# A change to a kernel

A Trainium2 kernel in raw Bass for eight cores. Each change is traced through the code before it is run; then its result is given, and at the end why.

## The inputs

From the reference program:

~~~python
D_MODEL = 1024
BATCH = 8
SEQ = 2048
DEPTH = 2
GRID_W = 64
ROPE_THETA = 10000.0
EPS = 1e-6
Q_BLOCK = 128
A_HEADS = 8
A_KV_HEADS = 2
A_HEAD_DIM = 64
B_HEADS = 8
B_NOPE_DIM = 64
B_ROPE_DIM = 32
B_V_DIM = 64
B_Q_RANK = 256
B_KV_RANK = 256
C_HEADS = 4
C_DK = 128
C_DV = 128
C_GATE_RANK = 16
C_TAU = 16.0
C_CHUNK = 64
N_BRANCH = 3
D_FF = 2816
N_EXPERTS = 8
TOP_K = 2
D_FF_EXPERT = 3584
N_DENSE = (DEPTH + 1) // 2
N_MOE = DEPTH // 2
IN_SIZES = (A_HEADS * A_HEAD_DIM, A_KV_HEADS * A_HEAD_DIM, A_KV_HEADS * A_HEAD_DIM,
            B_Q_RANK, B_KV_RANK, B_ROPE_DIM,
            C_HEADS * C_DK, C_HEADS * C_DK, C_HEADS * C_DV, C_HEADS * C_DV, C_GATE_RANK, C_GATE_RANK,
            N_BRANCH * D_MODEL)
IN_WIDTH = sum(IN_SIZES)
kernel_name = 'hybrid_gated_gqa_mla_gla_moe_encoder'
def setup_inputs(seed: int = 0) -> dict:
    key = jax.random.key(seed)
    keys = jax.random.split(key, 28)
    def nrm(i, shape, scale):
        return scale * jax.random.normal(keys[i], shape, dtype=jnp.float32)
    def gain(i, shape):
        return 1.0 + nrm(i, shape, 0.01)
    return {
        'x': nrm(0, (BATCH, SEQ, D_MODEL), 1.0),
        'w_in': nrm(1, (DEPTH, D_MODEL, IN_WIDTH), D_MODEL ** -0.5),
        'b_gate': nrm(2, (DEPTH, N_BRANCH * D_MODEL), 0.02),
        'g_mix': gain(3, (DEPTH, D_MODEL)),
        'g_a_q': gain(4, (DEPTH, A_HEAD_DIM)),
        'g_a_k': gain(5, (DEPTH, A_HEAD_DIM)),
        'g_b_q': gain(6, (DEPTH, B_Q_RANK)),
        'w_b_q_up': nrm(7, (DEPTH, B_Q_RANK, B_HEADS * (B_NOPE_DIM + B_ROPE_DIM)), B_Q_RANK ** -0.5),
        'g_b_kv': gain(8, (DEPTH, B_KV_RANK)),
        'w_b_kv_up': nrm(9, (DEPTH, B_KV_RANK, B_HEADS * (B_NOPE_DIM + B_V_DIM)), B_KV_RANK ** -0.5),
        'w_c_af_up': nrm(10, (DEPTH, C_GATE_RANK, C_HEADS * C_DK), C_GATE_RANK ** -0.5),
        'b_c_af': nrm(11, (DEPTH, C_HEADS * C_DK), 0.1),
        'w_c_ab_up': nrm(12, (DEPTH, C_GATE_RANK, C_HEADS * C_DK), C_GATE_RANK ** -0.5),
        'b_c_ab': nrm(13, (DEPTH, C_HEADS * C_DK), 0.1),
        'g_c_out': gain(14, (DEPTH, C_DV)),
        'w_pa': nrm(15, (DEPTH, A_HEADS * A_HEAD_DIM, D_MODEL), (A_HEADS * A_HEAD_DIM) ** -0.5),
        'w_pb': nrm(16, (DEPTH, B_HEADS * B_V_DIM, D_MODEL), (B_HEADS * B_V_DIM) ** -0.5),
        'w_pc': nrm(17, (DEPTH, C_HEADS * C_DV, D_MODEL), (C_HEADS * C_DV) ** -0.5),
        'w_out': nrm(18, (DEPTH, D_MODEL, D_MODEL), D_MODEL ** -0.5),
        'g_ffn': gain(19, (DEPTH, D_MODEL)),
        'w_ff_gate': nrm(20, (N_DENSE, D_MODEL, D_FF), D_MODEL ** -0.5),
        'w_ff_up': nrm(21, (N_DENSE, D_MODEL, D_FF), D_MODEL ** -0.5),
        'w_ff_down': nrm(22, (N_DENSE, D_FF, D_MODEL), D_FF ** -0.5),
        'w_router': nrm(23, (N_MOE, D_MODEL, N_EXPERTS), D_MODEL ** -0.5),
        'w_e_gate': nrm(24, (N_MOE, N_EXPERTS, D_MODEL, D_FF_EXPERT), D_MODEL ** -0.5),
        'w_e_up': nrm(25, (N_MOE, N_EXPERTS, D_MODEL, D_FF_EXPERT), D_MODEL ** -0.5),
        'w_e_down': nrm(26, (N_MOE, N_EXPERTS, D_FF_EXPERT, D_MODEL), D_FF_EXPERT ** -0.5),
        'g_final': gain(27, (D_MODEL,)),
    }
~~~

## The kernel

This version passes the check below. Parts that the changes do not touch are left out, as marked.

~~~python
import numpy as np
import concourse.bass as bass
import concourse.mybir as mybir
from concourse.bass_utils import run_bass_kernel_spmd
from contextlib import ExitStack
F32 = mybir.dt.float32
BF16 = mybir.dt.bfloat16
AF = mybir.ActivationFunctionType
ALU = mybir.AluOpType
AX = mybir.AxisListType
T = 2048
D = 1024
NT = 16
# ... lines 14 to 16 left out
NEXP = 8
DFFE = 3584
EPS = 1e-6
ENGS = ("sp", "act", "dve", "pool", "pe")
SEM_EPOCH = 30000
CAP = 608
CAPT = (CAP + 127) // 128
SLOTS = 2048
I32 = mybir.dt.int32
class Gauge:
# ... lines 27 to 31 left out
    def see(self, *aps):
        for a in aps:
            if isinstance(a, bass.AP):
                self.names.add(a.tensor.name)
        return self
    def ew(self, out, *aps, extra=0.0):
        a, b = {"act": (0.19, 0.00081), "dve": (0.16, 0.00104), "pool": (0.2, 0.0021)}.get(self.eng, (0.1, 0.001))
        n = max([x.free_size() for x in (out,) + aps if isinstance(x, bass.AP)])
        self.t += a + b * n + extra
# ... lines 41 to 51 left out
    def copy(self, out=None, in_=None):
        return self.ew(out, in_)
    def tensor_copy(self, out=None, in_=None):
        return self.ew(out, in_)
    def tensor_tensor(self, out=None, in0=None, in1=None, op=None):
        return self.ew(out, in0, in1)
    def scalar_tensor_tensor(self, out=None, in0=None, scalar=None, in1=None, op0=None, op1=None):
        return self.ew(out, in0, in1, scalar)
    def tensor_scalar(self, out=None, in0=None, scalar1=None, scalar2=None, op0=None, op1=None):
        return self.ew(out, in0, scalar1, scalar2)
    def tensor_reduce(self, out=None, in_=None, axis=None, op=None):
        return self.ew(out, in_)
    def memset(self, out, value):
        return self.ew(out)
    def reciprocal(self, out=None, in_=None):
        return self.ew(out, in_, extra=0.0054 * out.free_size())
    def dma_start(self, out=None, in_=None):
# ... lines 69 to 75 stand in the diff
    def nop(self):
        self.t += 0.05
        return self
HOP = 0.1
DMA_LAT = 2.2
DMA_KB_US = 330.0
AHEAD = 0.25
class Sched:
    def __init__(self, nc, es):
        self.nc = nc
        self.es = es
        self.ops = []
        self.last_writer = {}
# ... lines 89 to 92 left out
        self.tiles = {}
        self.top = (nc.sbuf_base + 63) // 64 * 64
        self.uid = 0
    def alloc(self, stack, name, shape, dt):
        off = self.top
        t, self.top = self.alloc_at(name, shape, dt, off)
        def free():
            self.top = off
        stack.callback(free)
        return t
    def arena(self, off):
        at = [off]
        def tile(name, shape, dt):
            t, at[0] = self.alloc_at(name, shape, dt, at[0])
            return t
        tile.at = at
        return tile
    def alloc_at(self, name, shape, dt, off):
# ... lines 111 to 115 left out
        before = set()
        for o in self.tiles.values():
            if o["lo"] < off + size and off < o["hi"]:
                before |= o["ops"]
                before |= o["before"]
        inner = set()
        for i in before:
            inner |= self.ops[i]["deps"]
        self.tiles[t.name] = dict(lo=off, hi=off + size, ops=set(), before=frozenset(before - inner))
        for n in [n for n, o in self.tiles.items() if n != t.name and off <= o["lo"] and o["hi"] <= off + size]:
            del self.tiles[n]
        return t, off + size
    def op(self, eng, fn, reads=(), writes=(), dma=None, dma_batch=False, extra=()):
        deps = set(extra)
        for k in reads:
            w = self.last_writer.get(k)
            if w is not None:
                deps.add(w)
            if isinstance(k, tuple) and k and k[0] == "ps":
                for r in self.readers.get(k, ()):
                    if self.ops[r]["eng"] != eng:
                        deps.add(r)
        for k in writes:
            w = self.last_writer.get(k)
            if w is not None:
                deps.add(w)
            for r in self.readers.get(k, ()):
                deps.add(r)
        idx = len(self.ops)
        g = Gauge(eng)
        if fn is not None:
            fn(g)
        for n in g.names:
            o = self.tiles.get(n)
            if o is not None:
                deps |= o["before"]
                o["ops"].add(idx)
        o = dict(eng=eng, fn=fn, deps=deps, dma=dma, needed=False, idx=idx, t=g.t, kb=g.kb, prio=float(idx), after=None)
        if dma is not None:
            d = self.dma_sems.setdefault(dma, dict(total=0, batch=dma_batch))
            d["total"] += 16
            o["dma_val"] = d["total"]
            o["after"] = self.dma_last.get(dma)
            self.dma_last[dma] = idx
        self.ops.append(o)
        self.eng_ops[eng].append(idx)
        for k in reads:
            self.readers.setdefault(k, []).append(idx)
        for k in writes:
            self.last_writer[k] = idx
            self.readers[k] = []
        return idx
# ... lines 168 to 172 left out
    def cond_section(self, flag_ap, flag_key, sub):
        ex = frozenset(self.sinks())
# ... lines 175 to 177 left out
    def spread(self, cuts):
        lo, hi = cuts[0], cuts[-1]
        for a, b in zip(cuts, cuts[1:]):
            total = sum(self.ops[i]["t"] for i in range(a, b)) or 1.0
            done = 0.0
# ... lines 183 to 293 left out
            d = self.dma_sems[o["dma"]]
# ... lines 295 to 299 left out
    def waits_for(self, eng, dset, wm):
# ... lines 301 to 313 left out
    def run(self, ename, eng, final_waits=()):
        wm = {}
        for idx in self.eng_ops[ename]:
            o = self.ops[idx]
            self.waits_for(eng, o["deps"], wm)
            if "cond" in o:
                flag_ap, sub, ex = o["cond"]
                v = eng.value_load(flag_ap)
                with eng.If(v > 0):
                    self.waits_for(eng, ex, dict(wm))
# ... lines 324 to 329 left out
                ins.then_inc(self.dsem[o["dma"]], 16)
# ... lines 331 to 333 left out
        self.wm = wm
# ... lines 335 to 337 left out
    def finish(self, eng):
        self.waits_for(eng, self.last, dict(self.wm))
    def emit(self, final_waits=(), subs=()):
# ... lines 341 to 349 left out
        block.sync(lambda e: self.run("sp", e, final_waits))
# ... lines 351 to 365 left out
def rope_tables():
    GRID_W = 64
    rows = T // GRID_W
    row = np.repeat(np.arange(rows, dtype=np.float32), GRID_W)
    col = np.tile(np.arange(GRID_W, dtype=np.float32), rows)
    def tabs(rot_dim):
# ... lines 372 to 375 left out
        half = rot_dim // 2
# ... lines 377 to 389 left out
def consts_pack():
    c = {}
    c["ident"] = np.eye(128, dtype=np.float32)
    blk = np.zeros((128, 128), np.float32)
# ... lines 394 to 404 left out
    c["trib"] = (same & (s[:, None] >= s[None, :])).astype(np.float32)
    c["sut"] = (s[:, None] < s[None, :]).astype(np.float32)
    names = CONST_NAMES
    return np.ascontiguousarray(np.stack([c[n] for n in names], 1)), names
# ... lines 409 to 411 left out
def pack_inputs(inp):
    out = {}
    cst, _ = consts_pack()
    out["cst"] = cst
    cosA, sinA, tabB = rope_tables()
    out["ropeA"] = np.ascontiguousarray(np.stack([cosA, sinA], 1))
    out["ropeB"] = tabB
    pk96 = rope_partner_cols(32)
    for l in range(DEPTH):
        w_in = np.asarray(inp["w_in"][l])
        vec = np.zeros((128, NVEC), np.float32)
        vec[:, V_GMIX:V_GMIX + 8] = np.asarray(inp["g_mix"][l]).reshape(8, 128).T
        vec[:, V_GFFN:V_GFFN + 8] = np.asarray(inp["g_ffn"][l]).reshape(8, 128).T
        vec[:, V_GAQ] = np.tile(np.asarray(inp["g_a_q"][l]), 2)
        vec[:, V_GAK] = np.tile(np.asarray(inp["g_a_k"][l]), 2)
        vec[:, V_GBQ:V_GBQ + 2] = np.asarray(inp["g_b_q"][l]).reshape(2, 128).T
        vec[:, V_GBKV:V_GBKV + 2] = np.asarray(inp["g_b_kv"][l]).reshape(2, 128).T
        vec[:, V_GCO] = np.asarray(inp["g_c_out"][l])
        vec[:, V_BG:V_BG + 24] = np.asarray(inp["b_gate"][l]).reshape(24, 128).T
        out[f"vec{l}"] = vec
        out[f"wA{l}"] = lhsT(w_in, np.concatenate([O_AK + np.arange(128), O_AV + np.arange(128), O_AQ + np.arange(512)]))
        z64 = np.zeros((128, 8, 64), np.float32)
        kr = lhsT(w_in, O_BKR + np.arange(32))
        krp = lhsT(w_in, O_BKR + pk96)
        out[f"wB1{l}"] = np.ascontiguousarray(np.concatenate(
            [lhsT(w_in, O_BCQ + np.arange(256)), lhsT(w_in, O_BCKV + np.arange(256)), z64, kr, krp], axis=2))
        wq = np.asarray(inp["w_b_q_up"][l])
        wq_l = np.stack([lhsT(wq, h * 96 + np.concatenate([np.arange(96), 64 + pk96])) for h in range(8)], 2)
        wkv = np.asarray(inp["w_b_kv_up"][l])
        wk_l = np.stack([lhsT(wkv, h * 128 + np.arange(64)) for h in range(8)], 2)
        wv_l = np.stack([lhsT(wkv, h * 128 + 64 + np.arange(64)) for h in range(8)], 2)
        out[f"wB2{l}"] = np.ascontiguousarray(np.concatenate(
            [wq_l.reshape(128, -1), wk_l.reshape(128, -1), wv_l.reshape(128, -1)], axis=1))
        wc = []
        for h in range(4):
            sl = np.arange(h * 128, (h + 1) * 128)
            a = np.stack([lhsT(w_in, O_CQ + sl), lhsT(w_in, O_CK + sl), lhsT(w_in, O_CG + sl)], 2)
            b = lhsT(w_in, O_CV + sl)
            wc.append(np.concatenate([a.reshape(128, -1), b.reshape(128, -1)], 1))
        out[f"wC{l}"] = np.ascontiguousarray(np.stack(wc, 0))
        z16 = np.zeros((128, 8, 16), np.float32)
        out[f"wCg{l}"] = np.ascontiguousarray(np.concatenate(
            [lhsT(w_in, O_CAF + np.arange(16)), z16, lhsT(w_in, O_CAB + np.arange(16)), z16], 2))
        up = np.zeros((128, 4, 2, 128), np.float32)
# ... lines 456 to 463 left out
        out[f"wCup{l}"] = np.ascontiguousarray(up.reshape(128, -1))
        wps = [np.asarray(inp[n][l]) for n in ("w_pa", "w_pb", "w_pc")]
        wm = []
        for j in range(8):
            cj = np.arange(j * 128, (j + 1) * 128)
            for br in range(3):
                a = lhsT(wps[br], cj).reshape(128, -1)
                gts = lhsT(w_in, O_GATE + br * 1024 + cj).reshape(128, -1)
                wm.append(np.concatenate([a, gts], 1))
        out[f"wM{l}"] = np.ascontiguousarray(np.stack(wm, 0))
        wo = np.asarray(inp["w_out"][l])
        out[f"wO{l}"] = lhsT(wo, None)
    def gu_pack(wg, wu):
        blocks = []
        for g in range(wg.shape[1] // 256):
            parts = []
            for w in (wg, wu):
                parts.append(np.stack([lhsT(w, np.arange((2 * g + c) * 128, (2 * g + c + 1) * 128)) for c in range(2)], 1).reshape(128, -1))
            blocks.append(np.concatenate(parts, 1))
        return np.stack(blocks, 0)
    out["wF"] = np.ascontiguousarray(gu_pack(np.asarray(inp["w_ff_gate"][0]), np.asarray(inp["w_ff_up"][0])))
    out["wFd"] = np.ascontiguousarray(np.asarray(inp["w_ff_down"][0]).reshape(11, 2, 128, 1024).transpose(0, 2, 1, 3))
    out["wE"] = np.ascontiguousarray(np.concatenate(
        [gu_pack(np.asarray(inp["w_e_gate"][0][e]), np.asarray(inp["w_e_up"][0][e])) for e in range(NEXP)], 0))
    out["wEd"] = np.ascontiguousarray(np.asarray(inp["w_e_down"][0]).reshape(NEXP, 7, 4, 128, 2, 512).transpose(0, 4, 1, 3, 2, 5).reshape(NEXP, 2, 7, 128, 2048))
    out["wR"] = lhsT(np.asarray(inp["w_router"][0]), None)
    gains = [np.asarray(inp["g_mix"][0]), np.asarray(inp["g_ffn"][0]), np.asarray(inp["g_mix"][1]), np.asarray(inp["g_ffn"][1]), np.asarray(inp["g_final"])]
# ... lines 491 to 502 stand in the diff
    pass
def build_program(shapes):
    nc = bass.Bass("TRN2", target_bir_lowering=False)
    dr = {}
    for name, shp in shapes.items():
        dr[name] = nc.dram_tensor(name, list(shp), F32, kind="ExternalInput").ap()
# ... lines 509 to 519 stand in the diff
        sbt = S.alloc
        P = lambda name, shape, dt=F32: sbt(es, name, shape, dt)
        psall = es.enter_context(nc.psum_tensor("ps", [128, 4096], F32))
        ps = [psall[:, i * 512:(i + 1) * 512] for i in range(8)]
        rr = {}
        def psb(pool, banks):
            i = rr.get(pool, 0)
            rr[pool] = i + 1
            b = banks[i % len(banks)]
            return ps[b], ("ps", b)
        ALLB = [0, 1, 2, 3, 4, 5, 6, 7]
        PJ = [0, 1, 2, 3]
# ... lines 532 to 534 left out
        ssq = P("ssq", [128, NT])
# ... lines 536 to 544 left out
        CI = {n: i for i, n in enumerate(CONST_NAMES)}
# ... lines 546 to 548 left out
        cload("sp", cst[:], dr["cst"][:, :, :], "cst")
        for l in range(DEPTH):
            cload("sp", vec[l][:], dr[f"vec{l}"][:, :], ("vec", l))
# ... lines 552 to 558 left out
        rtm = sbt(hs, "rtm", [128, 4 * NT], F32)
        meta = sbt(hs, "meta", [128, NT, 2, 4], I32)
        cload("sp", rtm[:], dr["rtm"][:, :], "rtm")
        S.op("dve", lambda e: e.memset(meta[:], 0), writes=["meta"])
        S.op("dve", lambda e: e.tensor_copy(out=meta[:, :, :, 0:2], in_=rtm[:].rearrange("p (t q f) -> p t q f", t=NT, q=2)),
             reads=["rtm", "meta"], writes=["meta"])
        hT = sbt(hs, "hT", [128, 8, T], BF16)
# ... lines 566 to 575 left out
        def TT(tt):
            return slice(tt * 128, (tt + 1) * 128)
        def h_reads(tb):
            return [("hT", tt) for tt in range(4 * tb, 4 * tb + 4)]
        def load_gain(tile, i):
            C.gain = g = tile("gain", [128, D], F32)
            S.op("sp", lambda e: e.dma_start(out=g[:], in_=dr["gains"][i]), writes=["gain"], dma="gain")
        def token_rms(xt, xkey, tt):
            sq = C.sq[tt % 2]
            S.op("act", lambda e: e.activation(out=sq[:], in_=xt, func=AF.Square, accum_out=ssq[:, tt:tt + 1]),
                 reads=xkey if isinstance(xkey, list) else [xkey], writes=[("sq", tt % 2), ("ssq", tt)])
            S.op("act", lambda e: e.activation(out=ssq[:, tt:tt + 1], in_=ssq[:, tt:tt + 1], func=AF.Ln, bias=epsb[:, 0:1], scale=1.0 / D),
# ... lines 588 to 590 left out
        def token_scale(out, okey, xt, xkey, tt):
            g = C.gain
            S.op("dve", lambda e: e.scalar_tensor_tensor(out=out, in0=xt, scalar=ssq[:, tt:tt + 1], in1=g[:], op0=ALU.mult, op1=ALU.mult),
                 reads=(xkey if isinstance(xkey, list) else [xkey]) + [("ssq", tt), "gain"], writes=okey if isinstance(okey, list) else [okey])
        def to_hT(hb, hkey, tt, banks):
            p, pk = psb("tr", banks)
            pb = p.bitcast(BF16)
            def fn(e):
                ins = None
                for c in range(8):
                    ins = e.transpose(pb[:, TT(c)], hb[:, TT(c)], cstb[:, CI["ident"], :])
                return ins
            S.op("pe", fn, reads=[hkey, "cstb"], writes=[pk])
            S.op("act", lambda e: e.copy(out=hT[:, :, TT(tt)], in_=pb.rearrange("p (c t) -> p c t", c=8)), reads=[pk], writes=[("hT", tt)])
        def residual_begin(src, nbuf=4):
            C.xsrc = src
            for tt in range(nbuf - 1):
                residual_load(tt)
        def residual_load(tt):
            if tt < NT:
                s = tt % 4
                S.op("sp", lambda e, src=C.xsrc, xt=C.xr[s]: e.dma_start(out=xt[:], in_=dr[src][TT(tt), :]), reads=[("dram", C.xsrc, tt)],
                     writes=[("xr", s)], dma=f"xr{s}")
        def residual_add(po, pks, tt, dst):
            s = tt % 4
# ... lines 616 to 622 stand in the diff
        with ExitStack() as ph:
            load_gain(lambda *a: sbt(ph, *a), 0)
            C.sq = [sbt(ph, "sq", [128, D], BF16) for _ in range(2)]
            C.xr = [sbt(ph, "xr", [128, D], F32) for _ in range(4)]
            hb = [sbt(ph, "hb", [128, D], BF16) for _ in range(2)]
            mt0 = sbt(ph, "mt0", [128, 128, 4], I32)
            S.op("dve", lambda e: e.memset(mt0[:], 0), writes=["mt0"])
            spare = sbt(ph, "spare", [128, 128], F32)
            S.op("sp", lambda e: e.dma_start(out=spare[:], in_=dr["spare"][:, :]), writes=["spare"], dma="spare")
            S.op("dve", lambda e: e.tensor_copy(out=mt0[:, :, 1:2], in_=spare[:].unsqueeze(2)), reads=["spare", "mt0"], writes=["mt0"])
            residual_begin("x")
            for tt in range(NT):
                residual_load(tt + 3)
                xt, xkey = C.xr[tt % 4], ("xr", tt % 4)
                token_rms(xt[:], xkey, tt)
                token_scale(hb[tt % 2][:], ("hb", tt % 2), xt[:], xkey, tt)
                to_hT(hb[tt % 2], ("hb", tt % 2), tt, ALLB)
            S.op("sp", lambda e: e.dma_start(out=dr["mt"].rearrange("(p a) f -> p a f", p=128), in_=mt0[:]), reads=["mt0"], writes=["mt"], dma="mt0")
        for l in range(DEPTH):
            with ExitStack() as mixph:
                C.yT = [sbt(mixph, f"y{b}T", [128, 4, T], BF16) for b in range(3)]
# ... lines 644 to 656 left out
        S.emit(final_waits=[("sp", n) for n in S.dma_sems if n.startswith("yout")], subs=[sub])
    return nc
def attn_block(C, scale, k_ap, kkey, q, qkey, v_ap, vkey, PT, pk, middle=None):
    S, ps = C.S, C.ps
    acc, acck = ps[4], ("ps", 4)
    for kp in range(NT // 2):
# ... lines 663 to 671 left out
        def av(e, kp=kp, p_i=p_i):
            e.matmul(acc[:], v_ap(2 * kp), PT[p_i][:, 0:512], start=(kp == 0), stop=False)
            return e.matmul(acc[:], v_ap(2 * kp + 1), PT[p_i][:, 512:1024], start=False, stop=(kp == NT // 2 - 1))
# ... lines 675 to 680 left out
def attn_pair(C, par, num, den, nm, out, okey):
    S, acc, acck = C.S, C.ps[4], ("ps", 4)
    vr = slice(par * 64, par * 64 + 64)
    sr = slice((1 - par) * 64, (1 - par) * 64 + 64)
    S.op("dve", lambda e: e.tensor_copy(out=den[vr, :], in_=acc[sr, :]), reads=[acck], writes=[("den" + nm, par)])
    S.op("dve", lambda e: e.tensor_copy(out=num[vr, :], in_=acc[vr, :]), reads=[acck], writes=[("num" + nm, par)])
    if par == 1:
        dk = [("den" + nm, 0), ("den" + nm, 1)]
        S.op("dve", lambda e: e.reciprocal(out=den[:], in_=den[:]), reads=dk, writes=dk)
        S.op("pool", lambda e: e.tensor_tensor(out=out, in0=num[:], in1=den[:], op=ALU.mult),
             reads=dk + [("num" + nm, 0), ("num" + nm, 1)], writes=[okey])
# ... lines 692 to 694 left out
def mixer_A(C, l):
    S, dr, hT, vec, cstb, psb, sbt = C.S, C.dr, C.hT, C.vec, C.cstb, C.psb, C.sbt
    CI, TB, epsb = C.CI, C.TB, C.epsb
    yaT = C.yT[0]
    with ExitStack() as ph:
        C.abase = S.top
        wkv = sbt(ph, "wAkv", [128, 8, 256], BF16)
        wq = sbt(ph, "wAq", [128, 8, 256], BF16)
        kz = [[sbt(ph, "kz", [128, T], BF16) for _ in range(2)] for _ in range(2)]
        V = sbt(ph, "Va", [128, NT, 2, 192], BF16)
# ... lines 705 to 714 left out
        C.pt_rr = [0, 0]
        blk = cstb[:, CI["blk64"], :]
# ... lines 717 to 720 left out
        def norm_rope(w, wkey, tb, gcol):
            S.op("sp", lambda e: e.dma_start(out=rope[:], in_=dr["ropeA"][:, :, TB(tb)]), writes=["ropeA"], dma="ropeA")
            p1, p1k = one_bank(C)
# ... lines 724 to 726 left out
            p2, p2k = one_bank(C)
# ... lines 728 to 775 left out
def mixer_B(C, l):
    S, dr, hT, vec, psb, sbt = C.S, C.dr, C.hT, C.vec, C.psb, C.sbt
    TB, epsb, ones256 = C.TB, C.epsb, C.ones256
    ybT = C.yT[1]
    PJ = C.PJ
    with ExitStack() as ph:
# ... lines 782 to 788 left out
        with ExitStack() as ph1:
# ... lines 790 to 795 left out
            for tb in range(NB):
                for which in range(2):
# ... lines 798 to 800 left out
                    for c in range(2):
                        p1, p1k = psb("pj", PJ)
# ... lines 803 to 809 left out
                    p2, p2k = psb("pj", PJ)
# ... lines 811 to 817 left out
                    for c in range(2):
                        p1, p1k, si = pp[c]
# ... lines 820 to 831 left out
        over = S.arena(first)
# ... lines 833 to 838 left out
        C.pt_rr = [0, 0]
# ... lines 840 to 880 left out
def mixer_C(C, l, ph):
    S, nc, dr, hT, vec, cst, cstb, sbt, ps = C.S, C.nc, C.dr, C.hT, C.vec, C.cst, C.cstb, C.sbt, C.ps
# ... lines 883 to 920 left out
    for h in range(4):
# ... lines 922 to 924 left out
        for gi in range(NB):
# ... lines 926 to 940 left out
        def prologue(d, gi, pb_, part):
# ... lines 942 to 954 left out
            if part == 1:
# ... lines 956 to 967 left out
                col = 63 if d == 0 else 0
# ... lines 969 to 981 left out
            if part == 2:
                for ch_ in range(2):
                    rmask = cst[:, CI["trif"], 63:64] if ch_ == 0 else cst[:, CI["trib"], 64:65]
                    src = ps[5].bitcast(BF16)[:, 0:512]
                    dst = kd[ch_][:].rearrange("p a b -> p (a b)")
# ... lines 987 to 1002 left out
        def chain(d, gi, pb_, first, after_tile=None):
# ... lines 1004 to 1009 left out
            tiles = list(range(gi * 4, gi * 4 + 4))
            ob = 6
            po, pok = ps[ob], ("ps", ob)
# ... lines 1013 to 1055 left out
        for k_, (d, gi, first) in enumerate(steps):
            if k_ + 1 < len(steps):
                nd, ngi, npb = steps[k_ + 1][0], steps[k_ + 1][1], (k_ + 1) % 2
                prologue(nd, ngi, npb, 0)
                chain(d, gi, k_ % 2, first, after_tile=lambda ti, nd=nd, ngi=ngi, npb=npb: prologue(nd, ngi, npb, ti + 1) if ti < 3 else None)
            else:
                chain(d, gi, k_ % 2, first)
        for gi in range(NB):
            S.op("act", lambda e, gi=gi: e.activation(out=sqo, in_=oT[:, TB(gi)], func=AF.Square), reads=[("oT", gi)], writes=["sp"])
            C.mm(ps[5][:], [(ones128[:], sqo)], reads=["ones128", "sp"], writes=[("ps", 5)])
            S.op("act", lambda e: e.activation(out=rso[:], in_=ps[5][:], func=AF.Ln, bias=epsb[:, 0:1], scale=1.0), reads=[("ps", 5), "eps"], writes=["eb"])
            S.op("act", lambda e: e.activation(out=rso[:], in_=rso[:], func=AF.Exp, scale=-0.5), reads=["eb"], writes=["eb"])
            C.mm(ps[6][:], [(wl[:, k, 2, :], hT[:, k, TB(gi)]) for k in range(8)], reads=["wCh"] + C.h_reads(gi), writes=[("ps", 6)])
            S.op("act", lambda e: e.activation(out=sgo, in_=ps[6][:], func=AF.Silu), reads=[("ps", 6)], writes=["eg"])
            S.op("dve", lambda e, gi=gi: e.scalar_tensor_tensor(out=oT[:, TB(gi)], in0=oT[:, TB(gi)], scalar=vec[l][:, V_GCO:V_GCO + 1], in1=rso[:],
                                                             op0=ALU.mult, op1=ALU.mult), reads=[("oT", gi), "eb", ("vec", l)], writes=[("oT", gi)])
            S.op("dve", lambda e, gi=gi, h=h: e.tensor_tensor(out=ycT[:, h, TB(gi)], in0=oT[:, TB(gi)], in1=sgo, op=ALU.mult),
                 reads=[("oT", gi), "eg"], writes=[("y2T", h, gi)])
def merge_out(C, l):
    S, dr, hT, vec, sbt, psb, TB = C.S, C.dr, C.hT, C.vec, C.sbt, C.psb, C.TB
    yT = C.yT
    low, high = S.arena(S.top), S.arena(C.abase)
    mT = low("mT", [128, 8, T], BF16)
    C.wbase = low.at[0]
# ... lines 1080 to 1083 left out
    wm = [high("wm", [128, 1536], BF16) for _ in range(3)]
    wo = high("wo", [128, 8, D], BF16)
    C.sq = [high("sq", [128, D], BF16) for _ in range(2)]
    C.xr = [high("xr", [128, D], F32) for _ in range(4)]
    C.load_gain(high, 2 * l + 1)
    if True:
        if True:
            ykeys = [[k_ for k_ in S.last_writer if isinstance(k_, tuple) and k_[0] == f"y{br}T"] for br in range(3)]
            pi = 0
            si = 0
            def piece_dma(n):
                S.op("pool", lambda e, n=n: e.dma_start(out=wm[n % 3][:], in_=dr[f"wM{l}"][n]),
                     writes=[("wm", n % 3)], dma=f"wm{n % 3}")
# ... lines 1097 to 1099 left out
            for j in range(8):
                for br in range(3):
                    w_i = pi % 3
                    pi += 1
                    wp = wm[w_i][:, 0:512].rearrange("p (k m) -> p k m", k=4)
                    wgt = wm[w_i][:, 512:1536].rearrange("p (k m) -> p k m", k=8)
                    bcol = V_BG + br * 8 + j
                    for tb in range(NB):
                        pg, pgk = psb("mg", [0, 1, 2, 3])
                        C.mm(pg[:], [(wgt[:, k, :], hT[:, k, TB(tb)]) for k in range(8)], reads=[("wm", w_i)] + C.h_reads(tb), writes=[pgk])
                        pp, ppk = psb("mp", [4, 5, 6, 7])
                        C.mm(pp[:], [(wp[:, k, :], yT[br][:, k, TB(tb)]) for k in range(4)], reads=[("wm", w_i)] + ykeys[br], writes=[ppk])
# ... lines 1112 to 1119 left out
                        else:
                            S.op("dve", lambda e, pp=pp, s_i=s_i: e.tensor_tensor(out=tm[s_i][:], in0=pp[:], in1=sg[s_i][:], op=ALU.mult),
                                 reads=[ppk, ("sg", s_i)], writes=[("tm", s_i)])
                            if br == 1:
                                S.op("pool", lambda e, s_i=s_i, tb=tb: e.tensor_tensor(out=acc[:, tb, :], in0=acc[:, tb, :], in1=tm[s_i][:], op=ALU.add),
                                     reads=[("macc", tb), ("tm", s_i)], writes=[("macc", tb)])
                            else:
                                S.op("pool", lambda e, s_i=s_i, tb=tb, j=j: e.tensor_tensor(out=mT[:, j, TB(tb)], in0=acc[:, tb, :], in1=tm[s_i][:], op=ALU.add),
# ... lines 1128 to 1131 left out
        if l == 1:
            route_alloc(C, S.arena(C.wbase), high)
        else:
            hb = [high("hb", [128, D], BF16) for _ in range(2)]
        pend = []
        def close(tt):
            if l == 0:
                C.to_hT(hb[tt % 2], ("hb", tt % 2), tt, [4, 5, 6, 7])
            else:
                route_tile(C, tt)
        for tt in range(NT):
            b0 = (tt % 2) * 2
# ... lines 1144 to 1150 stand in the diff
            else:
                C.token_scale(C.h32[tt % 2][:], ("h32", tt % 2), xt[:], xkey, tt)
                route_cast(C, tt)
            pend.append(tt)
            if len(pend) > 1:
                close(pend.pop(0))
        while pend:
            close(pend.pop(0))
        if l == 1:
            route_count(C)
def swiglu_chunk(C, w, c, rhs, rkeys, segs, banks, out, okeys):
    S = C.S
# ... lines 1163 to 1172 left out
    for i, (a, b) in enumerate(segs):
        s_i = C.ffi % 3
        C.ffi += 1
        sg = C.sgf[s_i]
        pg, pu = pk[i], pk[n + i]
        S.op("act", lambda e, pg=pg, sg=sg, m=b - a: e.activation(out=sg[:, 0:m], in_=pg[0][:, 0:m], func=AF.Silu), reads=[pg[1]], writes=[("sgf", s_i)])
        S.op("dve", lambda e, pu=pu, sg=sg, m=b - a, a=a, b=b: e.tensor_tensor(out=out(a, b), in0=pu[0][:, 0:m], in1=sg[:, 0:m], op=ALU.mult),
             reads=[pu[1], ("sgf", s_i)], writes=[okeys[i]])
def ffn_dense(C):
    S, dr, sbt, hT, TT = C.S, C.dr, C.sbt, C.hT, C.TT
    NC = DFF // 128
    if True:
        low, mid = S.arena(S.top), S.arena(C.wbase)
        aT = low("aT", [128, NC, 1024], BF16)
        wf = [mid("wf", [128, 4096], BF16) for _ in range(3)]
        wd = S.arena(S.nc.sbuf_top - NC * D * 2)("wd", [128, NC, D], BF16)
        C.sq = [low("sq", [128, D], BF16) for _ in range(2)]
# ... lines 1190 to 1195 stand in the diff
        pend = []
        def close():
            while pend:
                tt = pend.pop(0)
                C.to_hT(hb[tt % 2], ("hb", tt % 2), tt, [0, 1, 2, 3])
        wi = 0
        for hf in range(2):
            base = hf * 1024
            for g in range(NC // 2):
                s = wi % 3
                wi += 1
                S.op("pool", lambda e, s=s, g=g: e.dma_start(out=wf[s][:], in_=dr["wF"][g]), writes=[("wf", s)], dma=f"wf{s}")
# ... lines 1208 to 1210 left out
                for c in range(2):
                    ch = 2 * g + c
                    swiglu_chunk(C, lambda v, c, k, wv=wv: wv[:, v, c, k, :], c, lambda k, a, b, base=base: hT[:, k, base + a:base + b],
                                 [("wf", s)] + C.h_reads(2 * hf) + C.h_reads(2 * hf + 1), [(0, 512), (512, 1024)], [0, 1, 2, 3],
                                 lambda a, b, ch=ch: aT[:, ch, a:b], [("aT", ch, 0), ("aT", ch, 1)])
                    close()
            for tl in range(8):
                tt = hf * 8 + tl
                b0 = 4 + (tt % 2) * 2
                def fn(e, b0=b0, tl=tl):
                    ins = None
                    for c in range(NC):
                        for half in range(2):
                            ins = e.matmul(C.ps[b0 + half], aT[:, c, TT(tl)], wd[:, c, half * 512:(half + 1) * 512], start=(c == 0), stop=(c == NC - 1))
                    return ins
                S.op("pe", fn, reads=[("wd", g) for g in range(NC // 2)] + [("aT", c, tl // 4) for c in range(NC)], writes=[("ps", b0), ("ps", b0 + 1)])
                close()
                xt, xkey = C.residual_add(C.psall[:, b0 * 512:b0 * 512 + D], [("ps", b0), ("ps", b0 + 1)], tt, "x2")
                C.token_rms(xt[:], xkey, tt)
                C.token_scale(hb[tt % 2][:], ("hb", tt % 2), xt[:], xkey, tt)
                pend.append(tt)
        close()
def route_alloc(C, low, high):
    S, dr = C.S, C.dr
    f = lambda n, s, dt=F32: high(n, s, dt)
    C.h32 = [low("h32", [128, D], F32) for _ in range(2)]
    C.hbr = [f("hbr", [128, D], BF16) for _ in range(3)]
    C.idx = [f("idx", [128, NT], I32) for _ in range(2)]
    C.h32T = [low("h32T", [128, 8, 128], F32) for _ in range(2)]
    C.wr = f("wr", [128, 8, 8])
    C.rt = f("rt", [128, 16])
    C.lgT = f("lgT", [128, 512])
    C.mcum = f("mcum", [128, NT + 1, NEXP], BF16)
    for n in ("lg", "lg2", "t8", "mk1", "mk2", "M", "slot", "sM", "sX", "W", "W2"):
        C.__dict__["r_" + n] = f("r_" + n, [128, 4, NEXP])
    C.r_Mb = f("r_Mb", [128, 4, NEXP], BF16)
    for n in ("m1", "m2", "tm", "w1", "w2", "lo", "hi"):
        C.__dict__["r_" + n] = f("r_" + n, [128, 4])
    S.op("sp", lambda e: e.dma_start(out=C.wr[:], in_=dr["wR"][:, :, :]), writes=["wR"], dma="wR")
    S.op("sp", lambda e: e.dma_start(out=C.rt[:], in_=dr["rt"][:, :]), writes=["rt"], dma="rt")
    S.op("dve", lambda e: e.memset(C.mcum[:, 0, :], 0.0), writes=[("mcum", 0)])
def route_cast(C, tt):
    S, hb, k = C.S, C.hbr[tt % 3], ("hbr", tt % 3)
    S.op("pool", lambda e: e.tensor_copy(out=hb[:], in_=C.h32[tt % 2][:]), reads=[("h32", tt % 2)], writes=[k])
    S.op("sp", lambda e: e.dma_start(out=C.dr["h3"][C.TT(tt), :], in_=hb[:]), reads=[k], writes=[("h3", tt)], dma=f"h3{tt % 3}")
def route_tile(C, tt):
    S, TT, cst, CI = C.S, C.TT, C.cst, C.CI
    h, hT_ = C.h32[tt % 2], C.h32T[tt % 2]
    def tr(e):
        ins = None
        for c in range(8):
            ins = e.transpose(C.psall[:, 2048 + c * 128:2048 + (c + 1) * 128], h[:, TT(c)], cst[:, CI["ident"], :])
        return ins
    S.op("pe", tr, reads=[("h32", tt % 2), "cst"], writes=[("ps", 4), ("ps", 5)])
    S.op("act", lambda e: e.copy(out=hT_[:], in_=C.psall[:, 2048:3072].rearrange("p (c t) -> p c t", c=8)), reads=[("ps", 4), ("ps", 5)], writes=[("h32T", tt % 2)])
    j = tt % 4
    def lgf(e):
        ins = None
        for c in range(8):
            ins = e.matmul(C.ps[6][0:8, TT(j)], C.wr[:, c, :], hT_[:, c, :], start=(c == 0), stop=(c == 7))
# ... lines 1271 to 1274 left out
def route_batch(C, b):
    S = C.S
    R = C.__dict__
    V = lambda n: R["r_" + n][:]
    bc = lambda n: R["r_" + n][:].unsqueeze(2).to_broadcast([128, 4, NEXP])
    k = lambda *n: ["r_" + x for x in n]
    def tt_(out, a, bb, op, reads, bcast=False):
# ... lines 1282 to 1326 left out
    S.op("dve", lambda e: e.tensor_scalar(out=C.idx[0][:, ix], in0=V("lo"), scalar1=65536.0, scalar2=None, op0=ALU.add), reads=k("lo"), writes=[("idx", 0, b)])
    S.op("dve", lambda e: e.tensor_copy(out=C.idx[1][:, ix], in_=V("hi")), reads=k("hi"), writes=[("idx", 1, b)])
    S.op("dve", lambda e: e.tensor_tensor(out=V("w1"), in0=V("w2"), in1=C.ones1[:, 0:4], op=ALU.add), reads=k("w2") + ["ones1"], writes=k("w1"))
# ... lines 1330 to 1333 left out
    tt_("W", "W", "W2", ALU.add, [])
    for q, (s, v) in enumerate((("sX", "lo"), ("sM", "hi"))):
        tt_("t8", s, v, ALU.is_equal, [], True)
        tt_("t8", "t8", "W", ALU.mult, [])
        S.op("dve", lambda e, q=q: e.tensor_reduce(out=C.meta[:, ix, q, 2:3].bitcast(F32).rearrange("p a b -> p (a b)"), in_=V("t8"), axis=AX.X, op=ALU.add),
             reads=k("t8") + ["meta"], writes=[("meta", q, b)])
    for j in range(4):
        tt = 4 * b + j
        for q in range(2):
            S.op("pool", lambda e, tt=tt, q=q: e.indirect_dma_start(out=C.dr["mt"], out_offset=bass.IndirectOffsetOnAxis(ap=C.idx[q][:, tt:tt + 1], axis=0),
                                                                    in_=C.meta[:, tt, q, :], in_offset=None),
                 reads=[("idx", q, b), ("meta", q, b), "meta", "mt"], writes=[("mtw", tt, q)], dma="mts", dma_batch=True)
def route_count(C):
    S = C.S
    S.op("pe", lambda e: e.matmul(C.ps[7][:, 0:8], C.onesb[:], C.mcum[:, NT, :], start=True, stop=True), reads=["onesb", ("mcum", NT)], writes=[("ps", 7)])
    S.op("dve", lambda e: e.tensor_reduce(out=C.r_m1[:, 0:1], in_=C.ps[7][:, 0:8], axis=AX.X, op=ALU.max), reads=[("ps", 7)], writes=["r_m1"])
    S.op("dve", lambda e: e.tensor_scalar(out=C.flag[:], in0=C.r_m1[:, 0:1], scalar1=float(CAP), scalar2=None, op0=ALU.is_gt), reads=["r_m1"], writes=["flag"])
def expert_tokens(C, S, ex, row0, n, ps_keys, banks):
    dr, TT = C.dr, C.TT
    full, rest = n // 128, n % 128
    r0 = ex * SLOTS + row0
    m = C.wm % 2
    C.wm += 1
    mt = C.mtab[m]
    rd = ["mt"] + [("mtw", tt, q) for tt in range(NT) for q in range(2)]
    S.op("sp", lambda e: e.dma_start(out=mt[:, 0:full, :], in_=dr["mt"][r0:r0 + full * 128, :].rearrange("(a p) f -> p a f", p=128)),
         reads=rd, writes=[("mtab", m)], dma=f"mtab{m}")
    if rest:
        S.op("sp", lambda e: e.dma_start(out=mt[0:rest, CAPT - 1, :], in_=dr["mt"][r0 + full * 128:r0 + n, :]), reads=rd, writes=[("mtabr", m)], dma=f"mtabr{m}")
    out = []
    for i in range((n + 127) // 128):
        w = min(128, n - i * 128)
        S.op("pool", lambda e, i=i, w=w, col=i if w == 128 else CAPT - 1: e.indirect_dma_start(out=C.xs[0:w, i, :], out_offset=None, in_=dr["h3"],
                                                         in_offset=bass.IndirectOffsetOnAxis(ap=mt[0:w, col, 0:1], axis=0)),
             reads=[("mtab" if w == 128 else "mtabr", m)] + [("h3", tt) for tt in range(NT)], writes=[("xs", i)], dma=f"xs{i}")
        def one(i=i, w=w):
            p, pk = C.psb(ps_keys, banks)
            pb = p.bitcast(BF16)
            def fn(e):
                ins = None
                for c in range(8):
                    ins = e.transpose(pb[:, c * 128:c * 128 + w], C.xs[0:w, i, TT(c)], C.cstb[0:w, C.CI["ident"], 0:w])
# ... lines 1376 to 1378 left out
            dst = C.xgT[:, :, i * 128:i * 128 + w]
            if i % 2:
                S.op("act", lambda e: e.copy(out=dst, in_=src), reads=[pk], writes=[("xgT", i)])
            else:
                S.op("dve", lambda e: e.tensor_copy(out=dst, in_=src), reads=[pk], writes=[("xgT", i)])
# ... lines 1384 to 1394 left out
def expert_block(C, S, ex, m, n, segs, hook=lambda name, i: None):
    dr, TT = C.dr, C.TT
    NC = DFFE // 128
    nt = (n + 127) // 128
    wd = [min(128, n - i * 128) for i in range(nt)]
    saved, C.S = C.S, S
    for g in range(NC // 2):
        n_ = C.wi
        C.wi += 1
        s = n_ % 3
        if n_ >= C.ahead[0]:
            load_gu(C, S, ex * 14 + g, s)
        wv = C.wgu[s][:].rearrange("p (v c k m) -> p v c k m", v=2, c=2, k=8)
        for c in range(2):
            ch = 2 * g + c
            swiglu_chunk(C, lambda v, c, k, wv=wv: wv[:, v, c, k, :], c, lambda k, a, b: C.xgT[:, k, a:b],
                         [("wgu", s)] + [("xgT", i) for i in range(nt)], segs, [5, 6, 7, 0, 1, 2, 3, 4],
# ... lines 1412 to 1417 stand in the diff
            n_ = C.wj
            C.wj += 1
            s = n_ % 5
            if n_ >= C.ahead[1]:
                load_dn(C, S, ex * 14 + half * 7 + q, s)
            wv = C.wdn[s][:].rearrange("p (c m) -> p c m", c=4)
            def fn(e, q=q, wv=wv, bk=bk):
                ins = None
                for c in range(4):
                    for i in range(nt):
                        ins = e.matmul(C.ps[bk[i]][0:wd[i], :], C.aT[:, 4 * q + c, i * 128:i * 128 + wd[i]], wv[:, c, :], start=(q == 0 and c == 0), stop=(q == NC // 4 - 1 and c == 3))
                return ins
            S.op("pe", fn, reads=[("wdn", s)] + [("aT", 4 * q + c, i) for c in range(4) for i in range(len(segs))], writes=[("ps", b) for b in bk])
            hook("p2", half * 7 + q)
        for i in range(nt):
            y_i = C.yi % 4
            C.yi += 1
            yst = C.yst[y_i]
            w = wd[i]
            col = i if w == 128 else CAPT - 1
            sc, rd = C.mtab[m][0:w, col, 2:3].bitcast(F32), [("ps", bk[i]), ("mtab" if w == 128 else "mtabr", m)]
            if i % 2:
                S.op("act", lambda e, yst=yst, b=bk[i], sc=sc, w=w: e.activation(out=yst[0:w, :], in_=C.ps[b][0:w, :], func=AF.Copy, scale=sc), reads=rd, writes=[("yst", y_i)])
            else:
# ... lines 1442 to 1486 stand in the diff
    ts, m = expert_tokens(C, S, 0, 0, CAP, "tr", [0, 1, 2, 3])
    for t in ts:
        t()
    segs = [(0, CAP // 2), (CAP // 2, CAP)]
    for ex in range(NEXP):
        nxt, nm = [], [0]
        def hook(name, i, ex=ex, nxt=nxt, nm=nm):
            if name == "p1" and i == 8 and ex + 1 < NEXP:
                ts, nm[0] = expert_tokens(C, S, ex + 1, 0, CAP, "tr", [5, 6, 7])
# ... lines 1496 to 1519 stand in the diff
        S.op("sp", lambda e, xt=xt, tt=tt: e.dma_start(out=C.y_out[TT(tt), :], in_=xt), reads=xk, dma=f"yout{tt % 4}")
# ... lines 1521 to 1528 stand in the diff
        while row < SLOTS:
            n = min(512, SLOTS - row)
            ts, m = expert_tokens(C, S2, ex, row, n, "tr", [5, 6, 7])
            for t in ts:
                t()
# ... lines 1534 to 1543 stand in the diff
    x = np.asarray(inputs["x"], dtype=np.float32)
    packed = pack_inputs(inputs)
    shapes = {k: v.shape for k, v in packed.items()}
    shapes["x"] = (T, D)
    nc = build_program(shapes)
    in_maps = []
    for b in range(8):
        m = dict(packed)
        m["x"] = np.ascontiguousarray(x[b])
        in_maps.append(m)
    res = run_bass_kernel_spmd(nc, in_maps, core_ids=list(range(8)))
    return np.stack([np.asarray(res.results[b]["y"], dtype=np.float32) for b in range(8)], 0)
~~~

## The check

Each version is built for the chip and then run in the instruction-level simulator with its race detector on. The run must end, and the outputs must be finite and agree with the reference within bounds. A version can fail by a data race, a semaphore race, a deadlock, NaN or inf, wrong values, a read of memory that it has not written, or a refusal by the build. The simulator fills memory that was never written with NaN and refuses most reads of bytes that still belong to an earlier tile.

## Change 1, to the kernel above

~~~diff
--- before.py
+++ after.py
@@ -69,7 +69,7 @@
         self.t += 1.0 if self.eng == "pool" else 0.06
         self.kb += in_.nbytes() / 1024 if isinstance(in_, bass.AP) else 0
         return self.see(out, in_)
-    def indirect_dma_start(self, out=None, out_offset=None, in_=None, in_offset=None):
+    def indirect_dma_start(self, out=None, out_offset=None, in_=None, in_offset=None, compute_op=None):
         self.t += 1.2
         self.kb += (in_ if in_offset is None else out).nbytes() / 1024
         return self.see(out if out_offset is None else out_offset.ap, in_ if in_offset is None else in_offset.ap)
@@ -491,12 +491,12 @@
     out["gains"] = np.ascontiguousarray(np.broadcast_to(np.stack(gains, 0)[:, None, :], (5, 128, 1024)).astype(np.float32))
     rt = np.concatenate([np.arange(8) * SLOTS, 8 - np.arange(8)]).astype(np.float32)
     tok = np.arange(NT)[None, :] * 128 + np.arange(128)[:, None]
-    rtm = np.stack([np.stack([tok, tok], -1), np.stack([tok, tok + T], -1)], 2).reshape(128, -1)
+    rtm = np.broadcast_to(tok[:, :, None], (128, NT, 4)).reshape(128, -1)
     out["rtm"] = np.ascontiguousarray(rtm.astype(np.float32))
     row = np.arange(NEXP * SLOTS)
     slot = row % SLOTS
-    piece = np.where(slot < CAP, slot // 128, CAPT + (slot - CAP) // 128)
-    out["spare"] = np.ascontiguousarray((2 * T + row // SLOTS * (CAPT + SLOTS // 128) + piece).reshape(128, 128).astype(np.float32))
+    spare = np.where(slot < CAP, slot, (slot - CAP) % 512)
+    out["spare"] = np.ascontiguousarray((T + spare).reshape(128, 128).astype(np.float32))
     out["rt"] = np.ascontiguousarray(np.broadcast_to(rt, (128, 16)))
     return out
 class Ctx:
@@ -509,11 +509,10 @@
     y_out = nc.dram_tensor("y", [T, D], F32, kind="ExternalOutput").ap()
     dr["x1"] = nc.dram_tensor("x1", [T, D], F32, kind="Internal").ap()
     dr["x2"] = nc.dram_tensor("x2", [T, D], F32, kind="Internal").ap()
-    dr["x3"] = nc.dram_tensor("x3", [T, D], F32, kind="Internal").ap()
     dr["h3"] = nc.dram_tensor("h3", [T, D], BF16, kind="Internal").ap()
     dr["mt"] = nc.dram_tensor("mt", [NEXP * SLOTS, 4], I32, kind="Internal").ap()
     for half in range(2):
-        dr[f"yt{half}"] = nc.dram_tensor(f"yt{half}", [2 * T + 256, 512], F32, kind="Internal").ap()
+        dr[f"xh{half}"] = nc.dram_tensor(f"xh{half}", [T + CAPT * 128, 512], F32, kind="Internal").ap()
     es = ExitStack()
     with es:
         S = Sched(nc, es)
@@ -616,7 +615,12 @@
             xt = C.xr[s]
             residual_load(tt + 3)
             S.op("dve", lambda e: e.tensor_tensor(out=xt[:], in0=xt[:], in1=po, op=ALU.add), reads=list(pks) + [("xr", s)], writes=[("xr", s)])
-            S.op("sp", lambda e: e.dma_start(out=dr[dst][TT(tt), :], in_=xt[:]), reads=[("xr", s)], writes=[("dram", dst, tt)], dma=f"xw{s}")
+            if dst == "xh":
+                for half in range(2):
+                    S.op("sp", lambda e, half=half: e.dma_start(out=dr[f"xh{half}"][TT(tt), :], in_=xt[:, half * 512:half * 512 + 512]), reads=[("xr", s)],
+                         writes=[("xh", half, tt)], dma=f"xw{half}_{s}")
+            else:
+                S.op("sp", lambda e: e.dma_start(out=dr[dst][TT(tt), :], in_=xt[:]), reads=[("xr", s)], writes=[("dram", dst, tt)], dma=f"xw{s}")
             return xt, ("xr", s)
         C = Ctx()
         C.__dict__.update(locals())
@@ -1144,7 +1148,7 @@
             po = C.psall[:, b0 * 512:b0 * 512 + D]
             for half in range(2):
                 C.mm(C.ps[b0 + half], [(mT[:, k, C.TT(tt)], wo[:, k, half * 512:(half + 1) * 512]) for k in range(8)], reads=["wo"] + [("mT", k, tt // 4) for k in range(8)], writes=[("ps", b0 + half)])
-            xt, xkey = C.residual_add(po, [("ps", b0), ("ps", b0 + 1)], tt, "x1" if l == 0 else "x3")
+            xt, xkey = C.residual_add(po, [("ps", b0), ("ps", b0 + 1)], tt, "x1" if l == 0 else "xh")
             C.token_rms(xt[:], xkey, tt)
             if l == 0:
                 C.token_scale(hb[tt % 2][:], ("hb", tt % 2), xt[:], xkey, tt)
@@ -1190,6 +1194,12 @@
         C.xr = [low("xr", [128, D], F32) for _ in range(4)]
         hb = [low("hb", [128, D], BF16) for _ in range(2)]
         C.sgf = [mid("sgf", [128, 512], F32) for _ in range(3)]
+        zero = mid("zero", [128, 512], F32)
+        S.op("dve", lambda e: e.memset(zero[:], 0.0), writes=["zero"])
+        for half in range(2):
+            for a in range(CAPT):
+                S.op("sp", lambda e, half=half, a=a: e.dma_start(out=dr[f"xh{half}"][T + a * 128:T + a * 128 + 128, :], in_=zero[:]), reads=["zero"],
+                     writes=[("xhs", half, a)], dma="xhs", dma_batch=True)
         C.ffi = 0
         C.load_gain(low, 2)
         C.residual_begin("x1")
@@ -1412,6 +1422,8 @@
                          lambda a, b, ch=ch: C.aT[:, ch, a:b], [("aT", ch, i) for i in range(len(segs))])
         hook("p1", g)
     C.S = saved
+    blk = C.blk = C.blk + 1
+    before = [[("xh", half, tt) for tt in range(NT)] + [("xhs", half, a) for a in range(CAPT)] + [("xa", 1 - blk % 2, i, half) for i in range(CAPT)] for half in range(2)]
     for half in range(2):
         bk = [(half * 5 + i) % 8 for i in range(nt)]
         for q in range(NC // 4):
@@ -1442,45 +1454,29 @@
                 S.op("dve", lambda e, yst=yst, b=bk[i], sc=sc, w=w: e.tensor_scalar(out=yst[0:w, :], in0=C.ps[b][0:w, :], scalar1=sc, scalar2=None, op0=ALU.mult),
                      reads=rd, writes=[("yst", y_i)])
             S.op("pool", lambda e, yst=yst, col=col, half=half, w=w: e.indirect_dma_start(
-                out=dr[f"yt{half}"], out_offset=bass.IndirectOffsetOnAxis(ap=C.mtab[m][0:w, col, 1:2], axis=0), in_=yst[0:w, :], in_offset=None),
-                reads=[("yst", y_i), ("mtab" if w == 128 else "mtabr", m)], writes=[("yt", ex, i, half)], dma=f"yst{y_i}")
+                out=dr[f"xh{half}"], out_offset=bass.IndirectOffsetOnAxis(ap=C.mtab[m][0:w, col, 1:2], axis=0), in_=yst[0:w, :], in_offset=None, compute_op=ALU.add),
+                reads=[("yst", y_i)] + before[half] + [ ("mtab" if w == 128 else "mtabr", m)], writes=[("xa", blk % 2, i, half)], dma=f"yst{y_i}")
 def moe(C):
     S, dr, sbt, TT = C.S, C.dr, C.sbt, C.TT
     ph = C.es.enter_context(ExitStack())
-    base = S.top
     C.xgT = sbt(ph, "xgT", [128, 8, CAPT * 128], BF16)
     C.xs = sbt(ph, "xs", [128, CAPT, D], BF16)
     C.sgf = [sbt(ph, "sgf", [128, 512], F32) for _ in range(3)]
     C.wgu = [sbt(ph, "wgu", [128, 4096], BF16) for _ in range(3)]
-    ntail = (S.top - base) // 2048
     C.yst = [sbt(ph, "yst", [128, 512], F32) for _ in range(4)]
     C.mtab = [sbt(ph, "mtab", [128, CAPT, 4], I32) for _ in range(2)]
     C.wdn = [sbt(ph, "wdn", [128, 2048], BF16) for _ in range(5)]
     C.aT = sbt(ph, "aT", [128, DFFE // 128, CAP], BF16)
     C.xres = sbt(ph, "xres", [128, NT, D], F32)
+    done = [[("xa", q, i, half) for q in range(2) for i in range(CAPT)] + [("xhs", half, a) for a in range(CAPT)] for half in range(2)]
     C.sq = [sbt(ph, "sq", [128, D], BF16) for _ in range(2)]
-    ygt = [sbt(ph, "ygt", [128, 512], F32) for _ in range(4)]
     C.load_gain(lambda *a: sbt(ph, *a), 4)
-    C.wi = C.wj = C.yi = C.ffi = C.wm = 0
+    C.wi = C.wj = C.yi = C.ffi = C.wm = C.blk = 0
     C.ahead = (3, 5)
-    gi = [0]
-    def combine(tt, q, half, tiles, nm):
-        s = gi[0] % len(tiles)
-        gi[0] += 1
-        t = tiles[s][:]
+    def xload(tt, half):
         cs = slice(half * 512, half * 512 + 512)
-        S.op("sp", lambda e: e.dma_start(out=t, in_=dr[f"yt{half}"][q * T + tt * 128:q * T + tt * 128 + 128, :]),
-             reads=[("yt", ex, i, half) for ex in range(NEXP - 1 + q) for i in range(CAPT)], writes=[(nm, s)], dma=f"{nm}_{s}")
-        S.op("dve", lambda e: e.tensor_tensor(out=C.xres[:, tt, cs], in0=t, in1=C.xres[:, tt, cs], op=ALU.add),
-             reads=[(nm, s), ("xres", tt, half)], writes=[("xres", tt, half)])
-    def xload(tt):
-        S.op("sp", lambda e: e.dma_start(out=C.xres[:, tt, :], in_=dr["x3"][TT(tt), :]), reads=[("dram", "x3", tt)], writes=[("xres", tt, 0), ("xres", tt, 1)],
-             dma="xres", dma_batch=True, extra=[S.last_writer[("aT", 2 * (tt // 2), 0)]])
-    tail = []
-    def tail_tiles():
-        over = S.arena(base)
-        tail.extend(over("ytl", [128, 512], F32) for _ in range(ntail))
-        gi[0] = 0
+        S.op("sp", lambda e: e.dma_start(out=C.xres[:, tt, cs], in_=dr[f"xh{half}"][TT(tt), :]), reads=[("xh", half, tt)] + done[half],
+             writes=[("xres", tt, half)], dma=f"xres{half}_{tt % 8}")
     load_first(C, S)
     sub = overflow(C)
     S.cond_section(C.flag[0:1, 0:1], "flag", sub)
@@ -1496,24 +1492,13 @@
                 nxt.extend(ts)
             if name == "p2" and i < 5 and nxt:
                 nxt.pop(0)()
-            if ex == NEXP - 2 and name == "p1":
-                for tt in (2 * i, 2 * i + 1):
-                    if tt < NT:
-                        xload(tt)
-            if ex == NEXP - 1 and name == "p1" and i >= 2:
-                for half in range(2):
-                    combine(i - 2, 0, half, ygt, "ygt")
-            if ex == NEXP - 1 and name == "p2" and i < 4:
-                for half in range(2):
-                    combine(12 + i, 0, half, ygt, "ygt")
             if ex == NEXP - 1 and name == "p2" and i == 7:
-                tail_tiles()
                 for tt in range(NT):
-                    combine(tt, 1, 0, tail, "ytl")
+                    xload(tt, 0)
         expert_block(C, S, ex, m, CAP, segs, hook)
         m = nm[0]
     for tt in range(NT):
-        combine(tt, 1, 1, tail, "ytl")
+        xload(tt, 1)
         xt, xk = C.xres[:, tt, :], [("xres", tt, 0), ("xres", tt, 1)]
         C.token_rms(xt, xk, tt)
         C.token_scale(xt, xk, xt, xk, tt)
@@ -1521,8 +1506,8 @@
     return sub
 def overflow(C):
     S2 = Sched(C.nc, C.es)
-    keep = (C.wi, C.wj, C.yi, C.ffi, C.wm, C.rr.copy(), C.ahead)
-    C.wi = C.wj = C.yi = C.ffi = C.wm = 0
+    keep = (C.wi, C.wj, C.yi, C.ffi, C.wm, C.blk, C.rr.copy(), C.ahead)
+    C.wi = C.wj = C.yi = C.ffi = C.wm = C.blk = 0
     C.ahead = (0, 0)
     for ex in range(NEXP):
         row = CAP
@@ -1534,10 +1519,10 @@
             expert_block(C, S2, ex, m, n, [(0, n)])
             row += n
     load_first(C, S2)
-    C.wi, C.wj, C.yi, C.ffi, C.wm = keep[:5]
+    C.wi, C.wj, C.yi, C.ffi, C.wm, C.blk = keep[:6]
     C.rr.clear()
-    C.rr.update(keep[5])
-    C.ahead = keep[6]
+    C.rr.update(keep[6])
+    C.ahead = keep[7]
     return S2
 _CACHE = {}
 def kernel(**inputs):
~~~

### Trace

1. The hunks, in the diff's order.
 - `Gauge.indirect_dma_start` gains `compute_op`.
 - `rtm` becomes `[tok, tok]` for both q. `spare` becomes `T + slot` below CAP, and `T + (slot-CAP) % 512` above it.
 - `x3` and `yt{half}` go. `xh{half}` `[T+640, 512]` F32 arrives.
 - `residual_add` writes `xh` in two DMAs on semaphores `xw{half}_{s}`.
 - `merge_out` names `"xh"` for l=1.
 - `ffn_dense` adds the tile `zero` (2048 B) and ten `xhs` DMAs in a batch.
 - `expert_block` adds `C.blk` and `before`. Its scatter accumulates into `xh` under keys `("xa", blk % 2, i, half)`.
 - `moe` drops `combine`, `ygt` and `tail_tiles`. `xload(tt, half)` uses semaphores `xres{half}_{tt % 8}`.
 - `overflow` saves `C.blk`.

2. Indices. `tok` is `[128, NT]`, and broadcasting to `(128, NT, 4)` then flattening gives the order t, q, f. The view `"p (t q f) -> p t q f"` expects that order, so both columns hold the token. `spare` has 16384 entries as 128x128. The table `mt` is written with `"(p a) f -> p a f"`, so row p*128+a matches. The largest spare row is T+607 = 2655, below 2688. No access is out of bounds.

3. Are rows repeated within one accumulating DMA? The Trainium skill's DMA page says repeated indices in one DMA lose additions. A 128-slot piece of one expert holds distinct tokens, since a token picks two different experts. Unused slots hold T+slot, all distinct. In overflow, blocks 608..1119, 1120..1631 and 1632..2047 map to 0..511, 0..511 and 0..415, distinct within each block. The five pieces of one main block also share no row. Unused slots have weight 0 from `memset(mt0[:], 0)`. Closed.

4. Are accumulates of different experts ordered? The same page warns that an accumulate beside another access of its bytes loses one. Block 1 writes `("xa",1,i,h)` and reads `("xa",0,...)`, which has no writer. Block 2 writes parity 0 and reads parity 1, so it waits for all five of block 1. Block 3 reads parity 0. Block 8 writes parity 0 and reads block 7's parity 1. The chain is complete per half. `before` also carries all 16 `("xh", half, tt)` and the five `("xhs", half, a)`. The SWDGE requirement for accumulate is met by `S.op("pool", ...)`. Closed.

5. Overflow runs in `S2`, whose key tables are empty. `cond_section` collects `ex = frozenset(self.sinks())`, and `run` waits on `ex` inside the `If`, so earlier `xh` and zero writes come first. `finish` waits on `self.last`; its call is in left-out lines. `C.blk` is reset and restored with `keep[:6]`, and the indices for `rr` and `ahead` move to 6 and 7. The indices are consistent.

6. The semaphores `xw{half}_{s}`. Tile 0 and tile 4 share `xw0_0`. The store of tile 4 follows the add on `xr` slot 0, which follows the load, which writes `("xr", 0)` and therefore waits for both stores of tile 0, its readers. Closed: no two stores on one such semaphore are in flight together.

7. `zero` in SBUF. It comes after `wf` (24576) and `sgf` (6144) in `mid`, which starts at `C.wbase`. Could it run into `wd`, placed at the top minus 45056? The old `moe` tiles sum to 10240+10240+6144+24576+8192+160+20480+34048+65536+4096+8192+4096 = 195996, so with limit L the persistent base P is at most L-195996. With hT, meta and rtm (33536), yT (49152), mT (32768) and the three `mid` tiles (32768), `zero` ends at P+148224, at most L-47772. `wd` starts at L-45056. It clears by about 2.7 KB on printed tiles. `zero` is memset before its DMAs through key `"zero"`, and the ten DMAs use a batch semaphore waited at its total.

8. The `yst` semaphores. Slot 0 serves repeated pieces, and `xa` waiters use intermediate values. Refilling `yst` slot 0 writes `("yst", 0)`, whose reader is the earlier DMA, so the next DMA on `yst0` starts only after the earlier one landed. Closed.

9. The final loads. `xload(tt, 0)` runs at p2 i == 7, which is half 1, q 0, after the half-0 scatters of block 8 were recorded. `done[0]` finds blocks 7 and 8, and older blocks follow by the chain. The data order is sound, and half 1 is loaded after the block.

10. The semaphores of those loads. `dma=f"xres{half}_{tt % 8}"` has no `dma_batch`. For half 0 the loop records tt = 0..15 in a row: tt=0 gets `xres0_0` with `dma_val` 16, and tt=8 gets `xres0_0` with 32. Is the load of tt=8 ordered after completion of tt=0? Its reads are `("xh",0,8)` and `done[0]`; its write is `("xres",8,0)`. None names tile 0, and the destination bytes differ, so no slot is reused. `deps` lacks the tt=0 load.

11. The only link is `o["after"] = self.dma_last.get(dma)`, kept apart from `deps`. The printed `run` calls `self.waits_for(eng, o["deps"], wm)` and nothing printed waits on `after`. Its use is in left-out lines, where it may merely keep issue order. On printed lines both loads are issued from SP and are in flight together.

12. What does the consumer wait for? `token_rms` of tt=0 reads `("xres",0,0)`, written with value 16 on `xres0_0`. The DMA page says that with two DMAs in flight on one semaphore, early engine completions of the later one can fill the count before the earlier one has landed, and that completion is not FIFO per issuing engine. So `xres0_0 >= 16` can be met by a mixture of tt=0 and tt=8 increments. The same holds for tt=1..7 with 9..15.

13. Does passing code share semaphores so? `yout{tt % 4}` does, but its only waits on printed lines are the final ones, at the total. The old `xres` was a batch, and the old `ytl_{s}` and `ygt_{s}` were tied to tile slots. The new half-0 loads are the first non-batch semaphores with intermediate waits and no slot between uses. For half 1, `xload(8, 1)` is recorded after work on tiles 0..7; program order on SP would place it behind `yout` of tile 0, which waited for that tile, though reordering is not excluded.

14. Ranking. Indices, accumulate order and initial contents hold. The fault met first is the shared `xres0_k` semaphore. It escapes only if the left-out use of `after` makes the second DMA wait for the first to complete. The forecast is a semaphore race at the final loads.

Verdict before the run: it fails with a semaphore race (chance of passing: 36 in 100).

### Result

The version failed with a semaphore race.

~~~text
SemaphoreRace: Activation (I-12215) waits for semaphore $180 d_xres0_0 >= 16, which can be met by SP (I-1324) (incremented it to 16) and also by SP (I-1332) (incremented it to 32): on hardware the wait may pass after either.
~~~

## Trying a fix

Steps 10 to 12 found this fault: SP's I-1324 and I-1332 are most likely the half-0 loads of tiles 0 and 8, both on `d_xres0_0`, and Activation's I-12215 is the first tile's `token_rms`, waiting for 16. Each reuse must wait for the previous load, in both halves.

~~~diff
--- before.py
+++ after.py
@@ -1476,6 +1476,8 @@
     def xload(tt, half):
         cs = slice(half * 512, half * 512 + 512)
+        sem = f"xres{half}_{tt % 8}"
+        prev = S.dma_last.get(sem)
         S.op("sp", lambda e: e.dma_start(out=C.xres[:, tt, cs], in_=dr[f"xh{half}"][TT(tt), :]), reads=[("xh", half, tt)] + done[half],
-             writes=[("xres", tt, half)], dma=f"xres{half}_{tt % 8}")
+             writes=[("xres", tt, half)], dma=sem, extra=[] if prev is None else [prev])
     load_first(C, S)
     sub = overflow(C)
~~~

`extra` puts the earlier load into `deps`, so SP waits for 16 before issuing the DMA that raises the count to 32. That orders the second increment after the counted ones, in both halves. The semaphore count and SBUF use stay the same, and each added edge points to an earlier operation, so no cycle arises. The remaining risk is a second fault, in the accumulates or in the left-out wait logic. Chance of passing: 82 in 100.

The patched version passed the check.

The patched version passed, with no chip run. The run confirms that the added dependencies suffice for the detector. The patch cures the fault at the one place that names these semaphores. It keeps the change; a load of tiles 8 to 15 can no longer be in flight together with the load eight tiles before it in the same half. The words above that each reuse "must wait for the previous load" are too strict: an increment that the wait did not count is also safe when it is ordered after that wait, and loads that never share a semaphore need no such edge. The edge in half 1 was not tested alone.

## Why change 1 failed

The rule comes from the DMA page of the Trainium skill: completion is not FIFO per issuing engine, and two DMAs in flight on one semaphore let the later one's early increments fill the count. Before the change, the batch total of `xres` and the tile slots behind `ygt_{s}` and `ytl_{s}` kept the waits safe. A chip could be harmed too: `token_rms` could read `C.xres` before all of tile 0's half has landed. This is not run on a chip.

The trace in hindsight. The forecast was right, by the real cause. Steps 10 to 12 decided it.

One figure is false: the sizes listed in step 7 sum to 196000, not 195996. With P+148224, `zero` then ends at most at L-47776, which is 2720 bytes below `wd`, so the conclusion of step 7 stands on printed tiles. Step 5 left the call of `finish` open, and step 11 left the use of `after` open.

The result settles that `after` did not order the two completions. The patched version passes with the accumulate chain, the `xw` and `yst` semaphores, `zero` and the row tables unchanged, so the check found no fault in what steps 2 to 9 cover; for the chip that is not run. Nothing printed shows whether the check's inputs take the overflow arm, so the pass does not settle what steps 3 and 5 say of its blocks. Step 13's doubt about half 1 is removed by the same patch, since `prev` is taken in both halves.

To carry over. When loads move from reused tile slots to a large destination of their own, check every reused DMA semaphore on which a wait asks for less than the total. The next DMA's increment has to be ordered after the increments that the wait counts, or after the wait itself; a semaphore name taken modulo 8 gives neither order. A batch whose waits ask for the total is safe without it.
